# A change to a kernel

A Trainium2 kernel in Tile for eight cores. Each change is traced through the code before it is run; then its result is given, and at the end why.

## The inputs

From the reference program:

~~~python
D_MODEL = 2048
BATCH = 1
SEQ = 256
DEPTH = 1
CHUNK = 64
Q_BLOCK = 128
MIX_WIDTH = D_MODEL
MLA_HEADS = 8
MLA_Q_RANK = 512
MLA_KV_RANK = 256
MLA_NOPE_DIM = 128
MLA_ROPE_DIM = 64
MLA_V_DIM = 128
FOX_HEADS = 8
FOX_HEAD_DIM = 128
D_FF = 5632
MACARON_WEIGHT = 0.5
ROPE_THETA = 10000.0
EPS = 1e-6
N_MOD = 9
FOX_WIDTH = FOX_HEADS * FOX_HEAD_DIM
IN_SIZES = (MLA_Q_RANK, MLA_KV_RANK, MLA_ROPE_DIM, FOX_WIDTH, FOX_WIDTH, FOX_WIDTH, FOX_HEADS)
IN_WIDTH = sum(IN_SIZES)
IN_OFFSETS = tuple(int(v) for v in np.cumsum(IN_SIZES)[:-1])
kernel_name = "hybrid_mla_fox_macaron_adaln_block"
_drawn_inputs = setup_float32
def setup_float32(seed: int = 0) -> dict:
    key = jax.random.key(0)
    ks = jax.random.split(key, 32)
    f32 = jnp.float32
    L, D = DEPTH, D_MODEL
    def w(k, shape, fan_in, mult=1.0):
        return jax.random.normal(k, shape, f32) * (mult * fan_in ** -0.5)
    def gain(k, dim):
        return 1.0 + 0.05 * jax.random.normal(k, (L, dim), f32)
    return {
        "x": jax.random.normal(ks[0], (BATCH, SEQ, D), f32),
        "c": jax.random.normal(ks[1], (BATCH, D), f32),
        "w_ada": w(ks[2], (L, D, N_MOD * D), D, 0.5),
        "b_ada": 0.02 * jax.random.normal(ks[3], (L, N_MOD * D), f32),
        "g_ffn1_pre": gain(ks[4], D),
        "g_ffn1_post": gain(ks[5], D),
        "w1_gate": w(ks[6], (L, D, D_FF), D),
        "w1_up": w(ks[7], (L, D, D_FF), D),
        "w1_down": w(ks[8], (L, D_FF, D), D_FF),
        "g_mix_pre": gain(ks[9], D),
        "g_mix_post": gain(ks[10], D),
        "w_in": w(ks[11], (L, D, IN_WIDTH), D),
        "b_forget": jax.random.uniform(ks[12], (L, FOX_HEADS), f32, 1.0, 4.0),
        "g_q_a": gain(ks[13], MLA_Q_RANK),
        "w_uq": w(ks[14], (L, MLA_Q_RANK, MLA_HEADS * (MLA_NOPE_DIM + MLA_ROPE_DIM)), MLA_Q_RANK),
        "g_kv_a": gain(ks[15], MLA_KV_RANK),
        "w_ukv": w(ks[16], (L, MLA_KV_RANK, MLA_HEADS * (MLA_NOPE_DIM + MLA_V_DIM)), MLA_KV_RANK),
        "w_o": w(ks[17], (L, MIX_WIDTH, D), MIX_WIDTH),
        "g_ffn2_pre": gain(ks[18], D),
        "g_ffn2_post": gain(ks[19], D),
        "w2_gate": w(ks[20], (L, D, D_FF), D),
        "w2_up": w(ks[21], (L, D, D_FF), D),
        "w2_down": w(ks[22], (L, D_FF, D), D_FF),
    }
def setup_float32(seed=0):
    import zlib
    import numpy as np
    out = dict(_drawn_inputs(seed))
    spreads = {}
    factors = {'g_ffn1_pre': 5.306,
     'g_ffn1_post': 6.992,
     'g_mix_pre': 3.447,
     'g_mix_post': 3.882,
     'g_q_a': 8.0,
     'g_kv_a': 6.447,
     'g_ffn2_pre': 5.647,
     'g_ffn2_post': 8.0}
    for name, (base, spread) in spreads.items():
        noise = np.random.default_rng([zlib.crc32(name.encode()), seed]).standard_normal(out[name].shape)
        drawn = base * np.exp(spread * noise) if base else spread * noise
        out[name] = __import__('jax').numpy.asarray(drawn.astype(out[name].dtype))
    for name, factor in factors.items():
        out[name] = (out[name] * factor).astype(out[name].dtype)
    return out
def setup_inputs():
    return {k: jnp.asarray(v).astype(jnp.bfloat16) for k, v in setup_float32(0).items()}
~~~

## The kernel

This version passes the check below.

~~~python
import math
import numpy as np
import ml_dtypes
import concourse.bass as bass
from concourse import mybir
F32 = mybir.dt.float32
BF = mybir.dt.bfloat16
FH = mybir.dt.float16
AF = mybir.ActivationFunctionType
OP = mybir.AluOpType
AX = mybir.AxisListType
P = 128
D = 2048
KD = 16
NF = 6
EPS = 1e-6
WINDOW = 4
NEG = -1e30
def input_shard_spec():
    a = ("core_a", "core_b", "hbm")
    spec = {}
    for n in ("w1_gate", "w1_up", "w2_gate", "w2_up"):
        spec[n] = (None, None, a)
    for n in ("w1_down", "w2_down"):
        spec[n] = (None, a, None)
    return spec
def _consts():
    i = np.arange(P)
    ident = np.eye(P)
    chunk = np.where((i[None, :] // 64) <= (i[:, None] // 64), 0.0, NEG)
    causal = np.where(i[None, :] <= i[:, None], 0.0, NEG)
    cb = np.concatenate([ident, chunk, causal], axis=1).astype(ml_dtypes.bfloat16)
    s = -math.sqrt(128.0)
    tri = np.where(i[:, None] <= i[None, :], s, 0.0)
    u = np.concatenate([tri, np.full((P, P), s)], axis=1)
    half = 32
    inv = (np.float32(10000.0) ** (-np.arange(half, dtype=np.float32) / np.float32(half))).astype(np.float32)
    ang = np.arange(256, dtype=np.float32)[:, None] * inv[None, :]
    cos, sin = np.cos(ang).T, np.sin(ang).T
    c64 = np.concatenate([cos, cos], 0)
    s64 = np.concatenate([-sin, sin], 0)
    t2 = np.concatenate([c64, s64], 0)
    cf = t2.astype(np.float32)
    return cb, cf
def kernel(tc, ins, outs):
    nc = tc.nc
    out = outs[0]
    G = [list(range(8))]
    cbn, cfn = _consts()
    cb_d = nc.inline_tensor(cbn, name="cb")
    cf_d = nc.inline_tensor(cfn, name="cf")
    import contextlib
    with contextlib.ExitStack() as st:
        sb = st.enter_context(tc.sbuf_pool(name="sb", bufs=1))
        wk = st.enter_context(tc.sbuf_pool(name="wk", bufs=2))
        wad = st.enter_context(tc.sbuf_pool(name="wad", bufs=6))
        w1p = st.enter_context(tc.sbuf_pool(name="w1p", bufs=1))
        pg = st.enter_context(tc.psum_pool(name="pg", bufs=3))
        py = st.enter_context(tc.psum_pool(name="py", bufs=2))
        ps = st.enter_context(tc.psum_pool(name="ps", bufs=3))
        def T(shape, dt, name):
            return sb.tile(shape, dt, name=name, tag=name)
        def W(shape, dt, name):
            return wk.tile(shape, dt, name=name, tag=name)
        def V(shape, dt, name):
            return w1p.tile(shape, dt, name=name, tag=name)
        nc.scalar.preload_act_table_set("natural_log_exp_and_others")
        epst = T([P, 1], F32, "epst")
        nc.vector.memset(epst[:], EPS)
        def rsqrt(o, i, scale):
            nc.scalar.activation(o, i, AF.Ln, bias=epst[:], scale=scale)
            nc.scalar.activation(o, o, AF.Exp, scale=-0.5)
        def silu_mul(o, g, u, n):
            e = W([P, P], F32, "sg")
            nc.scalar.activation(e[0:n, :], g, AF.Exp, scale=-1.0)
            nc.scalar.activation(e[0:n, :], e[0:n, :], AF.Ln, bias=1.0)
            nc.scalar.activation(e[0:n, :], e[0:n, :], AF.Exp, scale=-1.0)
            nc.vector.tensor_mul(e[0:n, :], e[0:n, :], g)
            nc.vector.tensor_mul(o, e[0:n, :], u)
        st.enter_context(tc.manual_schedule(engines={mybir.EngineType.PE, mybir.EngineType.SP}))
        yrecv = [[T([P, 8, 256], FH, f"yrecv{i}{a}") for a in range(2)] for i in range(2)]
        hall = [[T([P, 8, 256], FH, f"hall{i}{a}") for a in range(2)] for i in range(2)]
        vsets = [[0, 1], [2, 4], [3], [5, 7], [6], [8]]
        modall = [T([P, 8, len(v) * 2], F32, f"modall{i}") for i, v in enumerate(vsets)]
        qall = [T([P, 4, 128], FH, f"qall{a}") for a in range(2)]
        kvall = [T([P, 2, 128], FH, f"kvall{a}") for a in range(2)]
        peall = [T([64, 128], FH, f"peall{a}") for a in range(2)]
        shared = [t[:] for l in (*yrecv, *hall) for t in l] + [t[:] for t in (*modall, *qall, *kvall, *peall)]
        nsem = 6 + 8 + 4 + 2
        ccst = st.enter_context(contextlib.ExitStack())
        cc = ccst.enter_context(tc.collective(replica_groups=G, shared_outs=shared, sems=nsem))
        semi = iter(cc.sems)
        def gather(dst, src, pattern):
            s = next(semi)
            i = cc.remote_dma_broadcast_einops(dst, src, remote_sem=s, repeat=pattern)
            cc.wait_inc(s, i, acquire=[dst])
        heavy = []
        gates = []
        def load(dst, src):
            i = nc.sync.dma_start(out=dst, in_=src)
            if len(heavy) >= WINDOW:
                tc.add_manual_dep(i.ins, heavy[-WINDOW].ins.name,
                                  mybir.DependencyInfo(mybir.DependencyClass.Sync, mybir.DependencyReason.DATA), reason="window")
            for gi in gates:
                tc.add_manual_dep(i.ins, gi.name, mybir.DependencyInfo(mybir.DependencyClass.Sync, mybir.DependencyReason.DATA), reason="gate")
            gates.clear()
            heavy.append(i)
            return i
        cb = T([P, 3 * P], BF, "cb")
        nc.scalar.dma_start(out=cb[:], in_=cb_d[:, :])
        ident = cb[:, 0:P]
        identh_t = T([P, P], FH, "identh")
        nc.vector.tensor_copy(out=identh_t[:], in_=ident)
        identh = identh_t[:]
        chunkm = cb[:, P:2 * P]
        causalm = cb[:, 2 * P:3 * P]
        onesb_t = T([P, P], BF, "onesb")
        nc.vector.memset(onesb_t[:], 1.0)
        onesb = onesb_t[:]
        o256 = T([P, P], BF, "o256")
        nc.vector.memset(o256[:], 1.0 / 256)
        o512 = T([P, P], BF, "o512")
        nc.vector.memset(o512[:], 1.0 / 512)
        onesf_t = T([P, P], F32, "onesf")
        nc.vector.memset(onesf_t[:], 1.0)
        onesf = onesf_t[:]
        par = T([112, P], BF, "par")
        names = ["g_ffn1_pre", "g_ffn1_post", "g_mix_pre", "g_mix_post", "g_ffn2_pre", "g_ffn2_post"]
        nc.scalar.dma_start(out=par[0:16, :], in_=ins["c"][0, :].rearrange("(k p) -> k p", p=P))
        bown = T([9, 2, P], BF, "bown")
        bv = ins["b_ada"][0, :].rearrange("(j x) -> j x", j=9)
        x_tok = [wk.tile([P, D], BF, name="xtok", tag="big4") for a in range(2)]
        for a in range(2):
            load(x_tok[a][:], ins["x"][0, a * P:(a + 1) * P, :])
        pid = nc.sync.partition_id()
        pidv = nc.vector.partition_id()
        for n, name in enumerate(names):
            nc.gpsimd.dma_start(out=par[16 + n * 16:32 + n * 16, :], in_=ins[name][0, :].rearrange("(k p) -> k p", p=P))
        def load_ada(j):
            tt = []
            for h in range(2):
                t = wad.tile([P, 8, 256], BF, name="wada", tag="wada")
                tt.append(t)
                for e in range(2):
                    r0 = h * 1024 + e * 512
                    src = ins["w_ada"][0, r0:r0 + 512, bass.ds(pid * 256 + j * D, 256)]
                    load(t[:, e * 4:(e + 1) * 4, :], src.rearrange("(k p) c -> p k c", p=P))
            return tt
        wa = {0: load_ada(0), 1: load_ada(1)}
        nc.sync.dma_start(out=bown[:].rearrange("j c p -> j (c p)"), in_=bv[:, bass.ds(pid * 256, 256)])
        wA = T([P, KD, 768], BF, "wA")
        wB = T([P, KD, 640], BF, "wB")
        wd = T([P, 6, D], BF, "wd")
        nc.gpsimd.memset(wd[64:128, 2, :], 0.0)
        hT = [T([P, 6, P], FH, f"hT{a}") for a in range(2)]
        for a in range(2):
            nc.gpsimd.memset(hT[a][64:128, 2, :], 0.0)
        def load_gu(pre, nm, c0, n, t, off, kp):
            src = ins[f"{pre}_{nm}"][0, :, c0:c0 + n].rearrange("(k p) c -> p k c", p=P)
            for k in range(0, KD, kp):
                load(t[:, k:k + kp, off:off + n], src[:, k:k + kp, :])
        def load_d(pre, g):
            c = slice(g * 512, (g + 1) * 512)
            src = ins[f"{pre}_down"]
            load(wd[:, 0:2, c], src[0, 0:256, c].rearrange("(f p) c -> p f c", p=P))
            load(wd[0:64, 2, c], src[0, 256:320, c])
            load(wd[:, 3:5, c], src[0, 320:576, c].rearrange("(f p) c -> p f c", p=P))
            load(wd[:, 5, c], src[0, 576:704, c])
        def load_ffn(pre, extra={}):
            parts = [("gate", 0, 320, wA, 0, 4), ("up", 0, 256, wB, 0, 4), ("up", 256, 448, wA, 320, 2), ("gate", 320, 384, wB, 256, 2)]
            for n, pt in enumerate(parts):
                load_gu(pre, *pt)
                if n in extra:
                    extra[n]()
            for g in range(4):
                load_d(pre, g)
        xo = T([32, D], BF, "xo")
        for a in range(2):
            nc.sync.dma_start(out=xo[a * 16:(a + 1) * 16, :], in_=ins["x"][0, bass.ds(pid * 16 + a * P, 16), :])
        cf = T([P, 2 * P], F32, "cf")
        nc.sync.dma_start(out=cf[:], in_=cf_d[:, :])
        load_ffn("w1")
        pT_ps = ps.tile([P, 112], BF, name="pT_ps", tag="ps")
        nc.tensor.transpose(pT_ps[:, 0:16], par[0:16, :], ident[0:16, 0:16])
        cond = T([P, 16], FH, "cond")
        ce = T([P, 16], F32, "ce")
        nc.scalar.activation(ce[:], pT_ps[:, 0:16], AF.Exp, scale=-1.0)
        nc.vector.tensor_scalar(out=ce[:], in0=ce[:], scalar1=1.0, scalar2=None, op0=OP.add)
        nc.vector.reciprocal(out=ce[:], in_=ce[:])
        nc.vector.tensor_mul(cond[:], ce[:], pT_ps[:, 0:16])
        pT2 = ps.tile([P, 112], BF, name="pT2", tag="ps")
        nc.tensor.transpose(pT2[:, :], par[:, :], ident[0:112, 0:112])
        gains = T([P, 6, 16], F32, "gains")
        nc.vector.tensor_copy(out=gains[:].rearrange("p a b -> p (a b)"), in_=pT2[:, 16:112])
        badaT = T([P, 9, 2], F32, "badaT")
        def load_bias():
            bT = ps.tile([P, 2, 10], BF, name="bT", tag="ps")
            for c in range(2):
                nc.tensor.transpose(bT[:, c, 0:9], bown[:, c, :], ident[0:9, 0:9])
            nc.vector.tensor_copy(out=badaT[:].rearrange("p j c -> p c j"), in_=bT[:, :, 0:9])
        rope2 = cf[:, :]
        modown = {}
        def modvec(j):
            i = [i for i, v in enumerate(vsets) if j in v][0]
            if i not in modown:
                modown[i] = W([P, 2 * len(vsets[i])], F32, f"modown{i}")
            n = vsets[i].index(j)
            pm = ps.tile([P, 2], F32, name="pm", tag="ps")
            for c in range(2):
                for k in range(KD):
                    nc.tensor.matmul(pm[:, c:c + 1], lhsT=wa[j][k // 8][:, k % 8, c * P:(c + 1) * P],
                                     rhs=cond[:, k:k + 1], start=(k == 0), stop=(k == KD - 1))
            if j == 0:
                load_bias()
            nc.vector.tensor_add(modown[i][:, 2 * n:2 * n + 2], pm[:], badaT[:, j, :])
        def modsend(i):
            gather(modall[i][:], modown[i][:], "R p f -> S p R f")
        def mods(i):
            for j in vsets[i]:
                modvec(j)
            modsend(i)
        def mvec(j):
            for i, vs in enumerate(vsets):
                if j in vs:
                    n = vs.index(j)
                    return modall[i][:, :, 2 * n:2 * n + 2]
        def gain(i):
            return gains[:, i, :].rearrange("p (r c) -> p r c", c=2)
        def make_B(j_sc, gi, name):
            t = T([P, 8, 2], F32, name)
            nc.vector.scalar_tensor_tensor(out=t[:], in0=mvec(j_sc), scalar=1.0, in1=gain(gi), op0=OP.add, op1=OP.mult)
            return t[:].rearrange("p r c -> p (r c)")
        def make_A(j, gi, wgt, name):
            t = T([P, 8, 2], F32, name)
            nc.vector.scalar_tensor_tensor(out=t[:], in0=mvec(j), scalar=float(wgt), in1=gain(gi), op0=OP.mult, op1=OP.mult)
            return t[:].rearrange("p r c -> p (r c)")
        def make_S(j, name):
            t = T([P, 8, 2], F32, name)
            nc.vector.tensor_copy(out=t[:], in_=mvec(j))
            return t[:].rearrange("p r c -> p (r c)")
        xnT = [T([P, KD, P], FH, f"xnT{a}") for a in range(2)]
        h1 = xnT
        dgs = []
        for a in range(2):
            ss = W([P, 1], F32, "ss")
            junk = xnT[a][:].rearrange("p k t -> p (k t)").bitcast(BF)
            nc.scalar.activation(junk, x_tok[a][:], AF.Square, accum_out=ss[:])
            rs = W([P, 1], F32, "rs")
            rsqrt(rs[:], ss[:], 1.0 / D)
            dg = W([P, P], FH, "dg")
            nc.vector.tensor_scalar(out=dg[:], in0=ident, scalar1=rs[:], scalar2=None, op0=OP.mult)
            dgs.append(dg)
        def xprep(a, g):
            tp = py.tile([P, 4, P], F32, name="tp", tag="yp")
            for kk in range(4):
                k = g * 4 + kk
                nc.tensor.matmul(tp[:, kk, :], lhsT=x_tok[a][:, k * P:(k + 1) * P], rhs=dgs[a][:], start=True, stop=True)
            if g % 2 == 0:
                nc.scalar.copy(out=xnT[a][:, g * 4:(g + 1) * 4, :], in_=tp[:])
            else:
                nc.vector.tensor_copy(out=xnT[a][:, g * 4:(g + 1) * 4, :], in_=tp[:])
        xT = [T([P, KD, 16], F32, f"xT{a}") for a in range(2)]
        xx = [T([P, 16], F32, f"xx{a}") for a in range(2)]
        def own_x():
            tpo = ps.tile([P, KD, 32], BF, name="tpo", tag="ps")
            for k in range(KD):
                nc.tensor.transpose(tpo[:, k, :], xo[:, k * P:(k + 1) * P], ident[0:32, 0:32])
            for a in range(2):
                nc.vector.tensor_copy(out=xT[a][:], in_=tpo[:, :, a * 16:(a + 1) * 16])
        def own_xx():
            for a in range(2):
                sq = w1p.tile([P, 1, KD, 16], BF, name="xsq", tag="s3")
                nc.scalar.activation(sq[:, 0, :, :], xT[a][:], AF.Square)
                pst = colsums(sq[:], 1)
                nc.vector.tensor_copy(out=xx[a][:], in_=pst[:, 0, :])
        def warm(n):
            t = py.tile([P, 4, P], F32, name="warm", tag="yp")
            for _ in range(n):
                nc.tensor.matmul(t[:].rearrange("p a b -> p (a b)"), lhsT=ident, rhs=x_tok[0][:, 0:512], start=True, stop=True)
        for g in range(4):
            xprep(0, g)
        modvec(0)
        xprep(1, 0)
        xprep(1, 1)
        modvec(1)
        modsend(0)
        xprep(1, 2)
        xprep(1, 3)
        own_x()
        warm(5)
        B1 = make_B(1, 0, "B1")
        S1 = make_S(0, "S1")
        for a in range(2):
            for k in range(KD):
                if k % 4 == 2:
                    nc.scalar.activation(h1[a][:, k, :], xnT[a][:, k, :], AF.Identity, bias=S1[:, k:k + 1], scale=B1[:, k:k + 1])
                else:
                    (nc.gpsimd if k % 4 == 3 else nc.vector).tensor_scalar(
                        out=h1[a][:, k, :], in0=xnT[a][:, k, :], scalar1=B1[:, k:k + 1], scalar2=S1[:, k:k + 1], op0=OP.mult, op1=OP.add)
        def gate_up(f, hk, a):
            t = pg.tile([P, 2, P], F32, name="gu", tag="gu")
            gu_mm(f, hk, t, 0)
            gu_mm(f, hk, t, 1)
            gu_act(f, a, t)
        def gate_up_split(f, hk, a):
            t = pg.tile([P, 2, P], F32, name="gu", tag="gu")
            gu_mm(f, hk, t, 0)
            def rest():
                gu_mm(f, hk, t, 1)
                gu_act(f, a, t)
            return rest
        def gate_up2(hkf):
            tt = [pg.tile([P, 4, P], F32, name="gu2", tag="gu") for _ in range(2)]
            for a in range(2):
                for f in range(2):
                    gu_mm(f, hkf(a), tt[f][:, 2 * a:2 * a + 2, :], 0)
            for f in range(2):
                for a in range(2):
                    gu_mm(f, hkf(a), tt[f][:, 2 * a:2 * a + 2, :], 1)
                for a in range(2):
                    gu_act(f, a, tt[f][:, 2 * a:2 * a + 2, :])
        def gu_mm(f, hk, t, w):
            def mm(u, lf):
                for k in range(KD):
                    nc.tensor.matmul(t[:, u, :], lhsT=lf(k), rhs=hk(k), start=(k == 0), stop=(k == KD - 1))
            if f < 2:
                if w == 0:
                    mm(0, lambda k: wA[:, k, f * P:(f + 1) * P])
                else:
                    mm(1, lambda k: wB[:, k, f * P:(f + 1) * P])
            elif f == 2:
                if w == 0:
                    mm(0, lambda k: wA[:, k, 256:384])
            elif w == 0:
                mm(1, lambda k: wA[:, k, f * P:(f + 1) * P])
            else:
                mm(0, lambda k: wB[:, k, (f - 1) * P:f * P])
        def gu_act(f, a, t):
            if f == 2:
                silu_mul(hT[a][0:64, f, :], t[0:64, 0, :], t[64:128, 0, :], 64)
            else:
                silu_mul(hT[a][:, f, :], t[:, 0, :], t[:, 1, :], P)
        def proj_out(i, a, terms, fill=None, evac=None):
            ysend = wk.tile([P, 8, KD, 16], FH, name="ysend", tag="big4")
            for g in range(4):
                t = py.tile([P, 4, P], F32, name="yp", tag="yp")
                for jj in range(4):
                    dk = g * 4 + jj
                    for n, (lf, rhs) in enumerate(terms):
                        nc.tensor.matmul(t[:, jj, :], lhsT=lf(dk), rhs=rhs, start=(n == 0), stop=(n == len(terms) - 1))
                src = t[:].rearrange("p k (s t) -> p k s t", s=8)
                dst = ysend[:, :, g * 4:(g + 1) * 4, :].rearrange("p s k t -> p k s t")
                (evac or (nc.scalar.copy if g % 2 == 0 else nc.vector.tensor_copy))(out=dst, in_=src)
                if g % 2 == 1:
                    h = g // 2
                    s = next(semi)
                    o = yrecv[i][a][:, :, h * 128:(h + 1) * 128]
                    inc = cc.remote_dma_broadcast_einops(o, ysend[:, :, h * 8:(h + 1) * 8, :].rearrange("p s k t -> p s (k t)"),
                                                         remote_sem=s, rearrange="R p S f -> S p R f")
                    cc.wait_inc(s, inc, acquire=[o])
                if fill:
                    fill(g)
            return yrecv[i][a]
        def go(g, n=1):
            for _ in range(n):
                next(g, None)
        def reduce(yr):
            yp = ps.tile([P, KD, 16], F32, name="ysum", tag="ps")
            for h in range(2):
                for r in range(8):
                    nc.tensor.matmul(yp[:, h * 8:(h + 1) * 8, :].rearrange("p k t -> p (k t)"), lhsT=identh,
                                     rhs=yr[:, r, h * 128:(h + 1) * 128], start=(r == 0), stop=(r == 7))
            return yp
        def bk(v):
            return v.unsqueeze(2).to_broadcast([P, KD, 16])
        def bt(v):
            return v.unsqueeze(1).to_broadcast([P, KD, 16])
        def colsums(sq, n):
            pst = ps.tile([P, n, 16], F32, name="pst", tag="ps")
            for k in range(KD):
                nc.tensor.matmul(pst[:], lhsT=onesb, rhs=sq[:, :, k, :], start=(k == 0), stop=(k == KD - 1))
            return pst
        def exchange(yr, a, A, B, S, i, after=None):
            x, x2 = xT[a], xx[a]
            y = reduce(yr)
            s3 = V([P, 3, KD, 16], BF, "s3")
            t = V([P, KD, 16], F32, "yA")
            nc.scalar.activation(s3[:, 0, :, :], y[:], AF.Square)
            nc.vector.tensor_mul(t[:], y[:], bk(A))
            nc.scalar.activation(s3[:, 2, :, :], t[:], AF.Square)
            nc.vector.tensor_mul(s3[:, 1, :, :], x[:], t[:])
            yield
            pst = colsums(s3, 3)
            xb = V([P, KD, 16], F32, "xb")
            nc.vector.tensor_mul(xb[:], x[:], bk(B))
            tb = V([P, KD, 16], F32, "tb")
            nc.vector.tensor_mul(tb[:], t[:], bk(B))
            r = W([P, 16], F32, "r")
            rsqrt(r[:], pst[:, 0, :], 1.0 / D)
            u = W([P, 16], F32, "u")
            nc.vector.tensor_mul(u[:], pst[:, 2, :], r[:])
            nc.vector.scalar_tensor_tensor(out=u[:], in0=pst[:, 1, :], scalar=2.0, in1=u[:], op0=OP.mult, op1=OP.add)
            nc.vector.tensor_mul(u[:], u[:], r[:])
            nc.vector.tensor_add(x2[:], u[:], x2[:])
            r2 = W([P, 16], F32, "r2")
            rsqrt(r2[:], x2[:], 1.0 / D)
            nc.vector.tensor_mul(tb[:], tb[:], bt(r[:]))
            nc.vector.tensor_add(xb[:], xb[:], tb[:])
            nc.vector.tensor_mul(xb[:], xb[:], bt(r2[:]))
            ho = W([P, KD, 16], FH, "ho")
            last = nc.vector.tensor_add(ho[:], xb[:], bk(S))
            gather(hall[i][a][:], ho[:].rearrange("p k t -> p (k t)"), "R p f -> S p R f")
            with tc.issue_after(last.ins):
                nc.vector.tensor_mul(t[:], t[:], bt(r[:]))
                nc.vector.tensor_add(x[:], x[:], t[:])
            if after:
                after(last.ins)
            yield
        def hk_of(i, a):
            v = hall[i][a][:].rearrange("p r (k t) -> p r k t", t=16)
            return lambda k: v[:, :, k, :]
        def down(i, a, fill=None, evac=None):
            return proj_out(i, a, [((lambda dk, f=f: wd[:, f, dk * P:(dk + 1) * P]), hT[a][:, f, :]) for f in range(6)], fill, evac)
        wi = T([P, KD, 512], BF, "wi")
        wf = T([P, KD, 8], BF, "wf")
        w_in = ins["w_in"]
        def ld_in(c0, off, n):
            src = w_in[0, :, off].rearrange("(k p) c -> p k c", p=P)
            kp = 4 if n == 128 else 8 if n == 64 else 16
            for k in range(0, KD, kp):
                load(wi[:, k:k + kp, c0:c0 + n], src[:, k:k + kp, :])
        def load_mixer():
            nc.gpsimd.memset(wi[:, :, 105:128], 0.0)
            ld_in(0, bass.ds(pid * 64, 64), 64)
            ld_in(64, bass.ds(pid * 32 + 512, 32), 32)
            ld_in(97, bass.ds(pid * 8 + 768, 8), 8)
            nc.sync.dma_start(out=wf[:], in_=w_in[0, :, 3904:3912].rearrange("(k p) c -> p k c", p=P))
            wraw = wad.tile([P, 8, 256], BF, name="wraw", tag="wada")
            v = ins["w_uq"][0].rearrange("(p j) c -> p j c", j=4)
            nc.sync.dma_start(out=wraw[:, 0:4, 0:192], in_=v[:, :, bass.ds(pid * 192, 192)])
            nc.sync.dma_start(out=wraw[:, 0:4, 192:224], in_=v[:, :, bass.ds(pid * 192 + 160, 32)])
            nc.sync.dma_start(out=wraw[:, 0:4, 224:256], in_=v[:, :, bass.ds(pid * 192 + 128, 32)])
            v = ins["w_ukv"][0].rearrange("(p j) c -> p j c", j=2)
            nc.sync.dma_start(out=wraw[:, 4:6, :], in_=v[:, :, bass.ds(pid * 256, 256)])
            wuq = T([P, 4, 256], FH, "wuq")
            wkv = T([P, 2, 256], FH, "wkv")
            gq = T([P, 4], BF, "gq")
            nc.sync.dma_start(out=gq[:], in_=ins["g_q_a"][0, :].rearrange("(p j) -> p j", j=4))
            gkv = T([P, 2], BF, "gkv")
            nc.sync.dma_start(out=gkv[:], in_=ins["g_kv_a"][0, :].rearrange("(p j) -> p j", j=2))
            bf_ = T([P, 2], BF, "bf_")
            nc.sync.dma_start(out=bf_[96:97, 0:1], in_=ins["b_forget"][0:1, bass.ds(pid, 1)])
            for n in (2, 0, 1):
                ld_in(128 + n * 128, bass.ds(pid * 128 + 832 + n * 1024, 128), 128)
            wo = T([P, 2, D], BF, "wo")
            def load_wo():
              for n in range(2):
                for c in range(0, D, 1024):
                    load(wo[:, n, c:c + 1024], ins["w_o"][0, bass.ds(pid * 128 + n * 1024, 128), c:c + 1024])
            gqf = T([P, 6], F32, "gqf")
            bsel = T([P, 1], F32, "bsel")
            def prep(after):
                with tc.issue_after(after):
                    nc.vector.tensor_copy(out=wi[:, :, 96:97], in_=wf[:, :, bass.ds(pidv, 1)])
                    nc.vector.tensor_copy(out=bsel[96:97, :], in_=bf_[96:97, 0:1])
                    nc.vector.tensor_copy(out=gqf[:, 0:4], in_=gq[:])
                    nc.vector.tensor_copy(out=gqf[:, 4:6], in_=gkv[:])
                    for j in range(4):
                        nc.vector.tensor_scalar(out=wuq[:, j, :], in0=wraw[:, j, :], scalar1=gqf[:, j:j + 1], scalar2=None, op0=OP.mult)
                    for j in range(2):
                        nc.vector.tensor_scalar(out=wkv[:, j, :], in0=wraw[:, 4 + j, :], scalar1=gqf[:, 4 + j:5 + j], scalar2=None, op0=OP.mult)
            return wuq, wkv, wo, bsel, prep, load_wo
        def h1k(a):
            return lambda k: h1[a][:, k, :]
        gate_up2(h1k)
        for j in (2, 4, 3):
            wa[j] = load_ada(j)
        wuq, wkv, wo, bsel, prep, load_wo = load_mixer()
        gate_up(2, h1k(0), 0)
        gate_up(2, h1k(1), 1)
        for f in (3, 4, 5):
            gate_up(f, h1k(0), 0)
        own_xx()
        gate_up(3, h1k(1), 1)
        yrA = down(0, 0)
        gate_up(4, h1k(1), 1)
        modvec(2)
        modvec(4)
        modsend(1)
        gate_up(5, h1k(1), 1)
        modvec(3)
        modsend(2)
        A1, B2, S2 = make_A(2, 1, 0.5, "A1"), make_B(4, 2, "B2"), make_S(3, "S2")
        exA = exchange(yrA, 0, A1, B2, S2, 0, prep)
        go(exA)
        yrB = down(0, 1, lambda g: go(exA) if g == 0 else None, evac=nc.scalar.copy)
        load_wo()
        exB = exchange(yrB, 1, A1, B2, S2, 0)
        for j in (5, 7):
            wa[j] = load_ada(j)
        load_ffn("w2", {0: lambda: wa.update({6: load_ada(6)}), 3: lambda: wa.update({8: load_ada(8)})})
        kfT, vf, kn, kr, vm, lgf, nrow = [], [], [], [], [], [], []
        SCM = 1.0 / math.sqrt(192.0)
        SCF = 1.0 / math.sqrt(128.0)
        def softmax_p(S, n, scale):
            w = n * P
            mx = W([P, 1], F32, "mx")
            nc.vector.reduce_max(out=mx[:], in_=S[:, 0:w], axis=AX.X)
            nm = W([P, 1], F32, "nm")
            nc.vector.tensor_scalar(out=nm[:], in0=mx[:], scalar1=-scale, scalar2=None, op0=OP.mult)
            pr = V([P, 256], F32, "pr")
            sm = W([P, 1], F32, "sm")
            nc.scalar.activation(pr[:, 0:w], S[:, 0:w], AF.Exp, bias=nm[:], scale=scale, accum_out=sm[:])
            rc = W([P, 1], F32, "rc")
            nc.vector.reciprocal(out=rc[:], in_=sm[:])
            pb = W([P, 256], FH, "pb")
            nc.vector.tensor_scalar(out=pb[:, 0:w], in0=pr[:, 0:w], scalar1=rc[:], scalar2=None, op0=OP.mult)
            return pb
        def attend(pb, n, vs):
            pt = ps.tile([P, 2, P], FH, name="pt", tag="ps")
            for b in range(n):
                nc.tensor.transpose(pt[:, b, :], pb[:, b * P:(b + 1) * P], identh)
            pT = V([P, 2, P], FH, "pT")
            nc.vector.tensor_copy(out=pT[:, 0:n, :], in_=pt[:, 0:n, :])
            po = ps.tile([P, P], F32, name="po", tag="ps")
            for b in range(n):
                nc.tensor.matmul(po[:], lhsT=vs[b], rhs=pT[:, b, :], start=(b == 0), stop=(b == n - 1))
            oT = W([P, P], FH, "oT")
            nc.scalar.copy(out=oT[:], in_=po[:])
            return oT
        def mixer_half(a):
            hk = hk_of(0, a)
            def projT(c0, n):
                t = pg.tile([P, 2, P], F32, name="gu", tag="gu")
                for k in range(KD):
                    nc.tensor.matmul(t[0:n, 0, :], lhsT=wi[:, k, c0:c0 + n], rhs=hk(k), start=(k == 0), stop=(k == KD - 1))
                return t
            t = projT(0, 128)
            lat = V([105, P], FH, "lat")
            nc.vector.tensor_copy(out=lat[:], in_=t[0:105, 0, :])
            f96 = slice(96, 97)
            z = V([P, P], F32, "z")
            nc.vector.tensor_scalar(out=z[f96, :], in0=t[f96, 0, :], scalar1=bsel[f96, :], scalar2=None, op0=OP.add)
            s = next(semi)
            inc = cc.remote_dma_broadcast_einops(qall[a][:], lat[0:64, :], remote_sem=s, repeat="R (i j) f -> S (R i) j f", sizes={"j": 4})
            inc += cc.remote_dma_broadcast_einops(kvall[a][:], lat[64:96, :], remote_sem=s, repeat="R (i j) f -> S (R i) j f", sizes={"j": 2})
            inc += cc.remote_dma_broadcast_einops(peall[a][:], lat[97:105, :], remote_sem=s, repeat="R p f -> S (R p) f")
            cc.wait_inc(s, inc, acquire=[qall[a][:], kvall[a][:], peall[a][:]])
            yield
            t = projT(384, 128)
            vT = V([P, P], FH, "vT")
            nc.vector.tensor_copy(out=vT[:], in_=t[:, 0, :])
            tv = ps.tile([P, P], FH, name="tv", tag="ps")
            nc.tensor.transpose(tv[:], vT[:], identh)
            v = T([P, P], FH, f"vf{a}")
            nc.vector.tensor_copy(out=v[:], in_=tv[:])
            vf.append(v)
            yield
            az = V([P, P], F32, "az")
            nc.scalar.activation(az[f96, :], z[f96, :], AF.Abs)
            nc.scalar.activation(az[f96, :], az[f96, :], AF.Exp, scale=-1.0)
            nc.scalar.activation(az[f96, :], az[f96, :], AF.Ln, bias=1.0)
            nc.vector.scalar_tensor_tensor(out=z[f96, :], in0=z[f96, :], scalar=0.0, in1=az[f96, :], op0=OP.min, op1=OP.subtract)
            nc.vector.tensor_scalar(out=z[f96, :], in0=z[f96, :], scalar1=-math.sqrt(128.0), scalar2=None, op0=OP.mult)
            ncum = T([P, P], F32, f"ncum{a}")
            nc.vector.tensor_tensor_scan(out=ncum[f96, :], data0=onesf[f96, :], data1=z[f96, :],
                                         initial=0.0 if a == 0 else nrow[0][f96, P - 1:P], op0=OP.mult, op1=OP.add)
            nrow.append(ncum)
            t = projT(128, 128)
            qf = V([P, P], FH, "qf")
            nc.scalar.copy(out=qf[:], in_=t[:, 0, :])
            yield
            sk = V([P, 2, P], BF, "lsq2")
            nc.scalar.activation(sk[:], kvall[a][:], AF.Square)
            sq = V([P, 4, P], BF, "lsq4")
            nc.vector.tensor_mul(sq[:], qall[a][:], qall[a][:])
            t = pg.tile([P, 2, P], F32, name="pkv", tag="gu")
            tq = pg.tile([P, 2, P], F32, name="pq", tag="gu")
            pst = ps.tile([P, 2 * P + 1], F32, name="plat", tag="ps")
            for j in range(2):
                nc.tensor.matmul(t[:, 0, :], lhsT=wkv[:, j, 0:P], rhs=kvall[a][:, j, :], start=(j == 0), stop=(j == 1))
            for j in range(2):
                nc.tensor.matmul(t[:, 1, :], lhsT=kvall[a][:, j, :], rhs=wkv[:, j, P:2 * P], start=(j == 0), stop=(j == 1))
            for j in range(2):
                nc.tensor.matmul(pst[:, 0:P], lhsT=o256[:], rhs=sk[:, j, :], start=(j == 0), stop=(j == 1))
            for j in range(2):
                nc.tensor.matmul(pst[:, 2 * P:2 * P + 1], lhsT=sk[:, j, :], rhs=o256[:, 0:1], start=(j == 0), stop=(j == 1))
            for j in range(4):
                nc.tensor.matmul(pst[:, P:2 * P], lhsT=o512[:], rhs=sq[:, j, :], start=(j == 0), stop=(j == 3))
            for u in range(2):
                for j in range(4):
                    nc.tensor.matmul(tq[:, u, :], lhsT=wuq[:, j, u * P:(u + 1) * P], rhs=qall[a][:, j, :], start=(j == 0), stop=(j == 3))
            r = V([P, 2 * P + 1], F32, "lr")
            rsqrt(r[:], pst[:], 1.0)
            rr = V([P, P], F32, "rr")
            nc.vector.tensor_mul(rr[:], rope2[:, a * P:(a + 1) * P], r[:, P:2 * P])
            k_ = T([P, P], FH, f"kn{a}")
            nc.vector.tensor_mul(k_[:], t[:, 0, :], r[:, 0:P])
            kn.append(k_)
            v_ = T([P, P], FH, f"vm{a}")
            nc.scalar.activation(v_[:], t[:, 1, :], AF.Copy, scale=r[:, 2 * P:2 * P + 1])
            vm.append(v_)
            qm = V([P, P], FH, "qm")
            nc.vector.tensor_mul(qm[:], tq[:, 0, :], r[:, P:2 * P])
            rt = V([P, P], F32, "rt")
            nc.vector.tensor_mul(rt[:], tq[:, 1, :], rr[:])
            qr = V([64, P], FH, "qr")
            nc.vector.tensor_add(qr[:], rt[0:64, :], rt[64:128, :])
            k1 = w1p.tile([64, P], F32, name="k1", tag="rr")
            nc.vector.tensor_mul(k1[:], peall[a][:], rope2[0:64, a * P:(a + 1) * P])
            k2 = w1p.tile([64, P], F32, name="k2", tag="az")
            for h in range(2):
                src = slice(32 - h * 32, 64 - h * 32)
                nc.vector.tensor_mul(k2[h * 32:h * 32 + 32, :], peall[a][src, :], rope2[64 + h * 32:96 + h * 32, a * P:(a + 1) * P])
            kr_ = T([64, P], FH, f"kr{a}")
            nc.vector.tensor_add(kr_[:], k1[:], k2[:])
            kr.append(kr_)
            yield
            t = projT(256, 128)
            kf = T([P, P], FH, f"kf{a}")
            nc.vector.tensor_copy(out=kf[:], in_=t[:, 0, :])
            kfT.append(kf)
            S = ps.tile([P, 256], F32, name="S", tag="ps")
            for b in range(a + 1):
                o = S[:, b * P:(b + 1) * P]
                nc.tensor.matmul(o, lhsT=qf[:], rhs=kfT[b][:], start=True, stop=False)
                if b == a:
                    nc.tensor.matmul(o, lhsT=ident, rhs=causalm, start=False, stop=False)
                nc.tensor.matmul(o, lhsT=onesf[f96, :], rhs=nrow[b][f96, :], start=False, stop=True)
            pbF = softmax_p(S, a + 1, SCF)
            yield
            S = ps.tile([P, 256], F32, name="S", tag="ps")
            for b in range(a + 1):
                o = S[:, b * P:(b + 1) * P]
                nc.tensor.matmul(o, lhsT=qm[:], rhs=kn[b][:], start=True, stop=False)
                if b == a:
                    nc.tensor.matmul(o, lhsT=ident, rhs=chunkm, start=False, stop=False)
                nc.tensor.matmul(o, lhsT=qr[:], rhs=kr[b][:], start=False, stop=True)
            pbM = softmax_p(S, a + 1, SCM)
            yield
            oF = attend(pbF, a + 1, [t[:] for t in vf])
            yield
            oM = attend(pbM, a + 1, [t[:] for t in vm])
            yield
            yr2[a] = proj_out(1, a, [((lambda dk: wo[:, 0, dk * P:(dk + 1) * P]), oM[:]),
                                     ((lambda dk: wo[:, 1, dk * P:(dk + 1) * P]), oF[:])])
            yield
        yr2 = [None, None]
        mA, mB = mixer_half(0), mixer_half(1)
        go(mA, 3)
        go(mA)
        go(exB)
        go(mA, 2)
        go(exB)
        warm(4)
        go(mA, 3)
        modvec(5)
        modvec(7)
        modsend(3)
        go(mB)
        modvec(6)
        modsend(4)
        A2, B3, S3 = make_A(5, 3, 1.0, "A2"), make_B(7, 4, "B3"), make_S(6, "S3")
        go(mB, 2)
        ex2A = exchange(yr2[0], 0, A2, B3, S3, 1)
        go(ex2A)
        go(ex2A)
        go(mB, 2)
        warm(4)
        gate_up(0, hk_of(1, 0), 0)
        go(mB)
        gate_up(1, hk_of(1, 0), 0)
        go(mB, 3)
        ex2B = exchange(yr2[1], 1, A2, B3, S3, 1)
        gate_up(2, hk_of(1, 0), 0)
        gate_up(3, hk_of(1, 0), 0)
        go(ex2B)
        mods(5)
        go(ex2B)
        A3 = make_A(8, 5, 0.5, "A3")
        ccst.close()
        yrecv.append([sb.tile([P, 8, 256], FH, name=f"yr2{a}", tag=f"yrecv0{a}") for a in range(2)])
        fin = sb.tile([P, 2, D], BF, name="fin", tag="wi")
        cc = ccst.enter_context(tc.collective(replica_groups=G, shared_outs=[fin[:]] + [t[:] for t in yrecv[2]], sems=6))
        semi = iter(cc.sems)
        def final(yr, a):
            ys = reduce(yr)
            sq = V([P, 3, KD, 16], BF, "s3")
            nc.scalar.activation(sq[:, 0, :, :], ys[:], AF.Square)
            yA = V([P, KD, 16], F32, "yA")
            nc.vector.tensor_mul(yA[:], ys[:], bk(A3))
            pst = colsums(sq[:, 0:1], 1)
            r = W([P, 16], F32, "r")
            rsqrt(r[:], pst[:, 0, :], 1.0 / D)
            yield
            nc.vector.tensor_mul(yA[:], yA[:], bt(r[:]))
            xf = W([P, KD, 16], BF, "xf")
            nc.vector.tensor_add(xf[:], yA[:], xT[a][:])
            ob = sb.tile([16, KD, P], BF, name="ob", tag="xo")
            for g in range(2):
                tp = ps.tile([16, 8, P], BF, name="tpf", tag="ps")
                for kk in range(8):
                    nc.tensor.transpose(tp[:, kk, :], xf[:, g * 8 + kk, :], ident)
                if g == 0:
                    nc.scalar.copy(out=ob[:, 0:8, :], in_=tp[:])
                else:
                    nc.vector.tensor_copy(out=ob[:, 8:16, :], in_=tp[:])
            gather(fin[:, a, :], ob[:].rearrange("t k p -> t (k p)"), "R t f -> S (R t) f")
            nc.sync.dma_start(out=out[0, a * P:(a + 1) * P, :], in_=fin[:, a, :])
            yield
        gate_up(4, hk_of(1, 0), 0)
        gate_up(5, hk_of(1, 0), 0)
        fin_B0 = gate_up_split(0, hk_of(1, 1), 1)
        yr = down(2, 0)
        fin_B0()
        gate_up(1, hk_of(1, 1), 1)
        gate_up(2, hk_of(1, 1), 1)
        fA = final(yr, 0)
        go(fA)
        gate_up(3, hk_of(1, 1), 1)
        go(fA)
        for f in (4, 5):
            gate_up(f, hk_of(1, 1), 1)
        fB = final(down(2, 1), 1)
        go(fB, 2)
~~~

## The check

Each version is built for the chip and then run in the instruction-level simulator with its race detector on. The run must end, and the outputs must be finite and agree with the reference within bounds. A version can fail by a data race, a semaphore race, a deadlock, NaN or inf, wrong values, a read of memory that it has not written, or a refusal by the build. The simulator fills memory that was never written with NaN and refuses most reads of bytes that still belong to an earlier tile. Tile gives a tile its slot at its first write; tiles of one tag take their slots in the order in which the code first writes them, while other ready work may be reordered; a deadlock over slots is found when the kernel is built.

## Change 1, to the kernel above

~~~diff
--- before.py
+++ after.py
@@ -408,7 +408,7 @@
             nc.vector.tensor_add(xb[:], xb[:], tb[:])
             nc.vector.tensor_mul(xb[:], xb[:], bt(r2[:]))
             ho = W([P, KD, 16], FH, "ho")
-            last = nc.vector.tensor_add(ho[:], xb[:], bk(S))
+            last = nc.vector.tensor_add(ho[:], xb[:], bk(S() if callable(S) else S))
             gather(hall[i][a][:], ho[:].rearrange("p k t -> p (k t)"), "R p f -> S p R f")
             with tc.issue_after(last.ins):
                 nc.vector.tensor_mul(t[:], t[:], bt(r[:]))
@@ -496,9 +496,9 @@
         yrB = down(0, 1, lambda g: go(exA) if g == 0 else None, evac=nc.scalar.copy)
         load_wo()
         exB = exchange(yrB, 1, A1, B2, S2, 0)
-        for j in (5, 7):
+        for j in (5, 7, 6):
             wa[j] = load_ada(j)
-        load_ffn("w2", {0: lambda: wa.update({6: load_ada(6)}), 3: lambda: wa.update({8: load_ada(8)})})
+        load_ffn("w2", {3: lambda: wa.update({8: load_ada(8)})})
         kfT, vf, kn, kr, vm, lgf, nrow = [], [], [], [], [], [], []
         SCM = 1.0 / math.sqrt(192.0)
         SCF = 1.0 / math.sqrt(128.0)
@@ -657,21 +657,21 @@
         modvec(5)
         modvec(7)
         modsend(3)
-        go(mB)
+        go(mB, 2)
+        A2, B3 = make_A(5, 3, 1.0, "A2"), make_B(7, 4, "B3")
+        ex2A = exchange(yr2[0], 0, A2, B3, lambda: S3, 1)
+        go(ex2A)
         modvec(6)
         modsend(4)
-        A2, B3, S3 = make_A(5, 3, 1.0, "A2"), make_B(7, 4, "B3"), make_S(6, "S3")
-        go(mB, 2)
-        ex2A = exchange(yr2[0], 0, A2, B3, S3, 1)
+        S3 = make_S(6, "S3")
         go(ex2A)
-        go(ex2A)
-        go(mB, 2)
+        go(mB, 3)
         warm(4)
         gate_up(0, hk_of(1, 0), 0)
         go(mB)
         gate_up(1, hk_of(1, 0), 0)
         go(mB, 3)
-        ex2B = exchange(yr2[1], 1, A2, B3, S3, 1)
+        ex2B = exchange(yr2[1], 1, A2, B3, lambda: S3, 1)
         gate_up(2, hk_of(1, 0), 0)
         gate_up(3, hk_of(1, 0), 0)
         go(ex2B)
~~~

### Trace

1. The diff, hunk by hunk.
 - `exchange`: the operand of `last` becomes `bk(S() if callable(S) else S)`. It touches `ho`, `xb` and the shift vector.
 - Loads: `load_ada(6)` moves out of `load_ffn("w2", ...)`, where it followed the first gate part, to directly after ada 5 and 7. It touches tag `wada` (6 slots), the SP queue and the `heavy` window. The `extra` dict keeps only key 3.
 - Schedule: mB is advanced by 2 before `A2, B3`. `ex2A` is created and stepped once before `modvec(6)`/`modsend(4)`. `S3` follows, then the second `ex2A` step, then `go(mB, 3)`.
 - `ex2B` receives `lambda: S3`.

2. Is `S3` bound when the lambda runs? `exchange` is a generator, so its body starts at the first `go(ex2A)` and stops at the `yield` after `nc.vector.tensor_mul(s3[:, 1, :, :], x[:], t[:])`. `S` is evaluated only after that yield. The second `go(ex2A)` comes after `S3 = make_S(6, "S3")`. Both lines sit in the scope of `kernel`, so the closure cell is filled. For `ex2B`, both steps come later still. `make_S` returns a `[P, 16]` view and `bk` broadcasts it to `[P, KD, 16]` as before. For exA and exB, `S2` is an access-pattern view of a tile; the printed code never calls one, so the `else` branch should be taken. The class itself is not printed.

3. Who writes the bytes behind the new order? `A2` needs `mvec(5)` and `B3` needs `mvec(7)`, both in `modall[3]` (`vsets[3] = [5, 7]`). `modvec(5)`, `modvec(7)` and `modsend(3)` all precede them. `S3` reads `modall[4]`, filled by `modsend(4)`, whose gather acquires `modall[4][:]` one line earlier. `wa[6]` is now bound in the `for j in (5, 7, 6)` loop, before `modvec(6)`. `wa[8]` is still bound by key 3, before `mods(5)`. No read precedes its writer.

4. Count of mB steps. `mixer_half` has nine yields: after the sends, v, qf, the latent block, the Fox softmax, the MLA softmax, oF, oM and `proj_out`. The old calls were 1 + 2 + 2 + 1 + 3 = 9. The new ones are 2 + 3 + 1 + 3 = 9. At `gate_up(0, hk_of(1, 0), 0)` mB stands at step 5 both ways. `yr2[1]` is set in step 9, ahead of `ex2B`. `yr2[0]` is set in mA's ninth step: 3 + 1 + 2 + 3 = 9, ahead of the new place of `ex2A`. That closes.

5. Semaphores. `nsem` = 20, consumed as 6 modsends, 4 x 2 `proj_out` halves, 4 exchanges and 2 mixer halves. In the changed stretch the order is `modsend(3)`, mB's sends (step 1), `modsend(4)`, ex2A's gather. That is the old order too: mB step 2, now earlier, takes none, and neither does ex2A's first half. Each send has its own semaphore, and each waits for its own increment, so no other sender can satisfy a wait.

6. Slots of `wada`, in first-write order: ada0 = 0,1; ada1 = 2,3; ada2 = 4,5; ada4 = 6,7; ada3 = 8,9; wraw = 10; ada5 = 11,12; ada7 = 13,14; ada6 = 15,16; ada8 = 17,18. This sequence is identical before and after, since `load_gu` takes no `wada` tile. With six slots, tile 16 needs eleven releases, which means wraw as well as 0 to 9. Tile 17 needs ada5 released by `modvec(5)`.

7. Can SP, which runs in program order, block for ever at tile 16? wraw's last readers are the `wuq`/`wkv` scalings in `prep`, run behind exA's `last`. exA's second half is emitted in the fill of `down(0, 1)`. It needs `yrA` from all cores, `A1, B2, S2` from ada 2, 4 and 3, and w1's weights. All of those loads stand earlier on SP. `prep` also reads `wf`, `gq`, `gkv` and `bf_`, loaded inside `load_mixer`, also earlier. The loads now delayed behind ada6 are only the w2 gate part and its successors, and nothing feeding exA uses w2. No cycle appears.
 Before, ada6 waited behind `wA` being free of w1's `gate_up(5, h1k(1), 1)`; that wait is gone from its path.

8. Could ada8 close a cycle? It waits for `modvec(5)` on PE, which follows mA. mA needs `wi`, `wuq`, `wkv` and `wo`, all loaded earlier than ada5. `load_d` is behind ada8 on SP, and its first PE reader is `down(2, 0)`, after `modvec(5)`. The gate and up parts precede ada8. The window dependence in `load` points only to the load four places earlier, so it goes backward. This closes as well.

9. PE order. New: mB 1, mB 2, `reduce` for ex2A, modvec(6), ex2A's colsums, mB 3, 4, 5. The `reduce` waits for `yrecv[1][0]` from every core. Each core's sends come from mA's `proj_out`, ahead of this point on its PE, so no core needs another's later work. ex2A's vector half needs `S3`, so it needs every core's `modsend(4)`. The matmuls of `modvec(6)` need only `cond`, `wa[6]` and a PSUM slot, not ex2A's second half. No cross-core cycle.

10. PSUM slots, tag `ps`, three of them: mB step 2 takes tv, then ysum, pm, and pst. tv is released by the copy into `v`. ysum is released by the Square and the `tensor_mul` with `bk(A)`; the latter needs `A2` from `modall[3]`, already sent. pst needs only the oldest, tv, to be free, and at worst ysum. All readers depend on earlier PE work. The pm chain for ada6 is 2 x 16 matmuls with `start`/`stop` per column, the groups one after the other. The Trainium skill's PSUM page warns that when two groups open at once in the same bank and quadrant both use `start`, the second's `start` clears the first group's bits; here each column finishes before the next begins, and ysum stands in its own bank.

11. Do single-buffer tiles collide across the new gaps? Between ex2A's halves `s3` and `yA` live. In between run `modvec(6)`, `modsend(4)` and `make_S`, which take tags `ps`, `modown4` and `S3` only. `z` now lives from mB step 1 to step 3 across both ex2A halves, and ex2A uses tags s3, yA, xb, tb, r, u, r2, ho. `az` is taken in step 3 and by `k2` in step 4, in that order as before. `lat` is read by the sends and not rewritten by any later half. mB step 2 takes `vT` and `vf1`, neither shared with ex2A. `qf`, now after ex2A, is read in step 5. No tag order forms a loop.

12. PE reuse of `gu` (three slots): step 3 one, step 4 two, step 5 one, each evacuated by the vector or scalar engine. If a vector copy sits behind `last`, it waits for `modall[4]`, which by step 9 arrives. `big4`: the order of ysend tiles (down 0, down 1, mA, mB, ...) and of `warm(4)`, which reads `x_tok[0]`, is unchanged.

13. Values. `issue_after(last.ins)` still holds the updates of `t` and `x` behind `last`. `x2` and `x` for half 0 are written by exA, long finished. mB touches neither `xT` nor `xx`. The arithmetic is the same with the same operands.

14. Weighing. The riskiest new access is the late read of `S3` by `last` while the generator was started before `S3` existed; the second `go(ex2A)` after `S3 = make_S(6, "S3")` closes it. Next is ada6 earlier on SP, closed by the unchanged `wada` order and by `prep` depending on nothing behind it. What remains is the unprinted behaviour of `callable` on a view and scheduling of the free engines. The forecast is a pass.

Verdict before the run: it passes the check (chance of passing: 92 in 100).

### Result

The version passed the check.

## Why change 1 passed

A near version read memory that it had not written, or went out of bounds:

~~~text
concourse.bass_interp.WorkerFailure: Worker process crashed during simulation: 1 (exit code 1), 2 (exit code 1), 3 (exit code 1), 4 (exit code 1), 5 (exit code 1), 6 (exit code 1), 7 (exit code 1), 8 (exit code 1)
Worker 1 raised RuntimeError: Attempt to read data for sbuf tensor modall4_132 (id: 19) accessed memory that's uninitialized
(The other workers' errors are in this exception's `raised`, and on stderr.)
~~~

From that version to this one:

~~~diff
--- before.py
+++ after.py
@@ -409,5 +409,5 @@
             nc.vector.tensor_mul(xb[:], xb[:], bt(r2[:]))
             ho = W([P, KD, 16], FH, "ho")
-            last = nc.vector.tensor_add(ho[:], xb[:], bk(S))
+            last = nc.vector.tensor_add(ho[:], xb[:], bk(S() if callable(S) else S))
             gather(hall[i][a][:], ho[:].rearrange("p k t -> p (k t)"), "R p f -> S p R f")
             with tc.issue_after(last.ins):
@@ -659,9 +659,10 @@
         modsend(3)
         go(mB, 2)
-        A2, B3, S3 = make_A(5, 3, 1.0, "A2"), make_B(7, 4, "B3"), make_S(6, "S3")
-        ex2A = exchange(yr2[0], 0, A2, B3, S3, 1)
+        A2, B3 = make_A(5, 3, 1.0, "A2"), make_B(7, 4, "B3")
+        ex2A = exchange(yr2[0], 0, A2, B3, lambda: S3, 1)
         go(ex2A)
         modvec(6)
         modsend(4)
+        S3 = make_S(6, "S3")
         go(ex2A)
         go(mB, 3)
@@ -671,5 +672,5 @@
         gate_up(1, hk_of(1, 0), 0)
         go(mB, 3)
-        ex2B = exchange(yr2[1], 1, A2, B3, S3, 1)
+        ex2B = exchange(yr2[1], 1, A2, B3, lambda: S3, 1)
         gate_up(2, hk_of(1, 0), 0)
         gate_up(3, hk_of(1, 0), 0)
~~~

The riskiest place is the shift vector of `ex2A`. Its first half now runs before `modsend(4)`, but `modall[4]` is filled only by that gather.

Two lines keep it right. `S3 = make_S(6, "S3")` stands after `modsend(4)`. In `exchange`, `bk(S() if callable(S) else S)` evaluates the lambda only after the generator's first `yield`, so in the second `go(ex2A)`, when `S3` is bound.

In the near version `make_S(6, "S3")` stood before `modvec(6)` and `modsend(4)`. Its `tensor_copy` reads `modall[4]` through `mvec(6)`. The message, "sbuf tensor modall4_132 ... uninitialized", names that buffer; it does not name the reader, but `mvec(6)` is called only in `make_S(6, "S3")`, so this copy is the only read of `modall[4]`.

The deciding rule comes from the tools' settled facts and the code: `cc.wait_inc(..., acquire=[dst])` orders later accesses of `dst`, not earlier ones, so a read that stands earlier in the code does not wait for the arrivals. The original kernel was protected by building `S3` after `modsend(4)`.

`A2` and `B3` may stay early, because both read `modall[3]`, sent by `modsend(3)`. The lambda given to `ex2B` is not needed for order, since `S3` is already bound there.

The earlier `load_ada(6)` leaves the `wada` order unchanged, and its slots wait on nothing queued behind it on SP.

The trace in hindsight. Steps 2 and 3 decided it: the lambda is read after the yield, and `modall[4]` is acquired before `make_S`.

Step 7 is false in "`wA` being free of w1's `gate_up(5, h1k(1), 1)`". The w2 gate part writes `wA` columns 0:320, while f = 5 reads 640:768. The last w1 reader of 0:320 is `gate_up(2, h1k(1), 1)`, which reads 256:384. The conclusion of no cycle stands.

Step 5 is too wide in "Each send has its own semaphore": the three broadcasts of a mixer half share one `s` and one summed `inc`. No other group uses that semaphore, so its conclusion stands.

The recounts hold: 9 mB steps, 20 semaphores, 11 releases for tile 16.

Steps 2 and 14 rested on the unprinted behaviour of `callable` on a view. The pass settles that doubt and the cycle doubts of steps 7 to 10. The check runs in the simulator, not on a chip.

To carry over. When a generator's first half is moved ahead of a gather, check each operand built from the gathered buffer: its read must be issued after the `wait_inc` that acquires that buffer, and a deferred operand must be evaluated only after that.
